# A change to a kernel

A Trainium2 kernel in Tile. Each change is traced through the code before it is run; then its result is given, and at the end why.

## The inputs

From the reference program:

~~~python
D_MODEL = 2048
BATCH = 1
SEQ = 256
DEPTH = 1
DEC_BATCH = 8
DEC_SEQ = 16
PAST_LEN = 512
CHUNK = 64
Q_BLOCK = 128
EPS = 1e-6
MLA_HEADS = 8
Q_LORA = 512
KV_LORA = 512
NOPE_DIM = 128
ROPE_DIM = 64
V_DIM = 128
ROPE_THETA = 10000.0
MLA_SCALE = (NOPE_DIM + ROPE_DIM) ** -0.5
GLA_HEADS = 4
GLA_DK = 128
GLA_DV = 256
GATE_RANK = 16
GATE_TAU = 16.0
MLA_WIDTH = MLA_HEADS * V_DIM
GLA_WIDTH = GLA_HEADS * GLA_DV
MIX_WIDTH = MLA_WIDTH + GLA_WIDTH
IN_SPLITS = (Q_LORA, KV_LORA, ROPE_DIM, GLA_HEADS * GLA_DK, GLA_HEADS * GLA_DK, GLA_WIDTH, GATE_RANK, GLA_WIDTH)
D_IN = Q_LORA + KV_LORA + ROPE_DIM + 2 * GLA_HEADS * GLA_DK + GLA_WIDTH + GATE_RANK + GLA_WIDTH
D_FF = -(-8 * D_MODEL // (3 * 256)) * 256
PLE_DIM = 256
kernel_name = "hybrid_mla_gla_streaming_step"
_drawn_inputs = setup_inputs
def setup_inputs(seed: int = 0) -> dict:
    key = jax.random.key(seed)
    ks = jax.random.split(key, 32)
    def nrm(k, shape, scale):
        return jax.random.normal(k, shape, jnp.float32) * scale
    def gain(k, n):
        return 1.0 + 0.05 * jax.random.normal(k, (DEPTH, n), jnp.float32)
    return {
        "x_prompt": nrm(ks[0], (BATCH, SEQ, D_MODEL), 1.0),
        "x_sample": nrm(ks[1], (DEC_BATCH, DEC_SEQ, D_MODEL), 1.0),
        "cache_ckv": nrm(ks[2], (DEPTH, DEC_BATCH, PAST_LEN, KV_LORA), 1.0),
        "cache_krope": nrm(ks[3], (DEPTH, DEC_BATCH, PAST_LEN, ROPE_DIM), 1.0),
        "state_gla": nrm(ks[4], (DEPTH, DEC_BATCH, GLA_HEADS, GLA_DK, GLA_DV), 2.0),
        "p_prompt": nrm(ks[5], (DEPTH, BATCH, SEQ, PLE_DIM), 1.0),
        "p_sample": nrm(ks[6], (DEPTH, DEC_BATCH, DEC_SEQ, PLE_DIM), 1.0),
        "g_pre_mix": gain(ks[7], D_MODEL),
        "w_in": nrm(ks[8], (DEPTH, D_MODEL, D_IN), D_MODEL ** -0.5),
        "g_q": gain(ks[9], Q_LORA),
        "w_uq": nrm(ks[10], (DEPTH, Q_LORA, MLA_HEADS * (NOPE_DIM + ROPE_DIM)), Q_LORA ** -0.5),
        "w_uk": nrm(ks[11], (DEPTH, KV_LORA, MLA_HEADS, NOPE_DIM), KV_LORA ** -0.5),
        "g_kv": gain(ks[12], KV_LORA),
        "w_ga": nrm(ks[13], (DEPTH, GATE_RANK, GLA_HEADS * GLA_DK), GATE_RANK ** -0.5),
        "b_ga": nrm(ks[14], (DEPTH, GLA_HEADS * GLA_DK), 0.1),
        "w_uv": nrm(ks[15], (DEPTH, KV_LORA, MLA_HEADS, V_DIM), KV_LORA ** -0.5),
        "g_gla": gain(ks[16], GLA_DV),
        "w_out": nrm(ks[17], (DEPTH, MIX_WIDTH, D_MODEL), MIX_WIDTH ** -0.5),
        "g_post_mix": gain(ks[18], D_MODEL),
        "g_pre_ffn": gain(ks[19], D_MODEL),
        "w_gate": nrm(ks[20], (DEPTH, D_MODEL, D_FF), D_MODEL ** -0.5),
        "w_up": nrm(ks[21], (DEPTH, D_MODEL, D_FF), D_MODEL ** -0.5),
        "w_down": nrm(ks[22], (DEPTH, D_FF, D_MODEL), D_FF ** -0.5),
        "g_post_ffn": gain(ks[23], D_MODEL),
        "w_ple": nrm(ks[24], (DEPTH, PLE_DIM, D_MODEL), PLE_DIM ** -0.5),
        "w_ple_gate": nrm(ks[25], (DEPTH, D_MODEL, D_MODEL), D_MODEL ** -0.5),
    }
def setup_inputs(seed=0):
    import zlib
    import numpy as np
    out = dict(_drawn_inputs(seed))
    spreads = {}
    factors = {'g_q': 6.184}
    for name, (base, spread) in spreads.items():
        noise = np.random.default_rng([zlib.crc32(name.encode()), seed]).standard_normal(out[name].shape)
        drawn = base * np.exp(spread * noise) if base else spread * noise
        out[name] = __import__('jax').numpy.asarray(drawn.astype(out[name].dtype))
    for name, factor in factors.items():
        out[name] = (out[name] * factor).astype(out[name].dtype)
    return out
~~~

## The kernel

This version passes the check below. Parts that the changes do not touch are left out, as marked.

~~~python
from contextlib import ExitStack
import numpy as np
import concourse.bass as bass
import concourse.tile as tile
from concourse import mybir
from concourse._compat import with_exitstack
F32 = mybir.dt.float32
F32R = mybir.dt.float32r
AF = mybir.ActivationFunctionType
ALU = mybir.AluOpType
AX = mybir.AxisListType
P = 128
DM = 2048
TP = 256
NB = 8
LB = 16
TS = NB * LB
T = TP + TS
NK = DM // P
PAST = 512
EPS = 1e-6
CKV = 512
NOPE = 128
ROPE = 64
NH = 8
GH = 4
DV = 256
# ... lines 28 to 31 left out
QG_SCALE = float(128 ** -0.5)
LEVELS = ((64, 32, 16, 8, 4, 2, 1), (64, 32, 16, 8, 4, 2, 1), (8, 4, 2, 1))
LV = (64, 32, 16, 8, 4, 2, 1)
# ... lines 35 to 40 left out
NCST = C_DSW + P
D_UP, D_US, D_LV = 0, P, 2 * P
D_PAR = D_LV + 64 * len(LV)
NDST = D_PAR + 2
G_PRE, G_POST, G_FPRE, G_FPOST, G_Q, G_KV, G_GLA = 0, 16, 32, 48, 64, 68, 72
NG = 74
@with_exitstack
def layer(ctx: ExitStack, tc: tile.TileContext, I, O):
    nc = tc.nc
    pe, dve, act, pool, sp = nc.tensor, nc.vector, nc.scalar, nc.gpsimd, nc.sync
    const = ctx.enter_context(tc.tile_pool(name="const", bufs=1))
    stream = ctx.enter_context(tc.tile_pool(name="stream", bufs=3))
    acts = ctx.enter_context(tc.tile_pool(name="acts", bufs=1))
    psum = ctx.enter_context(tc.tile_pool(name="psum", bufs=4, space=bass.MemoryType.PSUM))
    def bank(name, tag="g"):
        return psum.tile([P, 512], F32, name=name, tag=tag)
    def load(src, cols, parts=P):
        raw = stream.tile([P, 2048], F32, name="raw", tag="raw")
        sp.dma_start(out=raw[:parts, :cols], in_=src)
        return raw
    def split(raw, cols, step=1024):
        out = []
        for c in range(0, cols, step):
            n = min(step, cols - c)
            h = stream.tile([P, 1024], F32R, name="wh", tag="wh")
            l = stream.tile([P, 1024], F32R, name="wl", tag="wl")
            act.copy(out=h[:, :n], in_=raw[:, c:c + n])
            dve.tensor_tensor(out=l[:, :n], in0=raw[:, c:c + n], in1=h.bitcast(F32)[:, :n], op=ALU.subtract)
            out.append((h, l))
        return out
    def weights(src, cols=2048, step=1024):
        with tc.high_priority(offset=PRIO):
            return split(load(src, cols), cols, step)
    def mm3(out, w, a, start, stop):
        pe.matmul(out, lhsT=w[0], rhs=a[0], start=start, stop=False)
        pe.matmul(out, lhsT=w[0], rhs=a[1], start=False, stop=False)
# ... lines 77 to 90 stand in the diff
    epst = const.tile([P, 3], F32, name="epst")
    dve.memset(epst[:, 0:1], EPS)
    dve.memset(epst[:, 1:2], 1.0)
    dve.memset(epst[:, 2:3], float(np.log(SCALE)))
    def g(col, n=0):
        return gains[:, col + n:col + n + 1]
    def rstd(out, total, n, logscale=False):
        act.activation(out=out, in_=total, func=AF.Ln, scale=1.0 / n, bias=epst[:, 0:1])
        if logscale:
# ... lines 100 to 131 stand in the diff
            if c == 3:
                order = [(k, n) for n in range(4) for k in range(4)]
            for k, n in order:
# ... lines 135 to 141 stand in the diff
    mla = mla_stack.enter_context(tc.tile_pool(name="mla", bufs=1))
    cst = mla.tile([P, NCST], F32, name="cst")
    ckv = mla.tile([P, 4, T], F32, name="ckv")
    cqn = mla.tile([P, 4, T], F32, name="cqn")
    krd = mla.tile([P, T], F32, name="krd")
    gla_stack = ExitStack()
    gla = gla_stack.enter_context(tc.tile_pool(name="gla", bufs=1))
    def tmp(pl, shape=(P, 512), bufs=6):
# ... lines 150 to 197 stand in the diff
    def win_tile(name, m=P):
        if m == P:
            subs = weights(I["win"][next(win)])
            ps = bank(name)
            gemm(ps[:, :T], subs, a, NK)
        else:
            subs = weights(I["wmisc"], NK * m, 8 * m)
# ... lines 205 to 216 stand in the diff
    dve.memset(glr[64:96], 1.0)
# ... lines 218 to 224 stand in the diff
    rstd(rxt, pr[:, 0:3], DM)
    for c in range(3):
        pz = bank("pz", "s")
        pe.matmul(pz, lhsT=glr[64:81, c * P:(c + 1) * P], rhs=wga[64:81], start=True, stop=True)
        e = tmp(gla)
        act.activation(out=e, in_=pz, func=AF.Abs)
        act.activation(out=e, in_=e, func=AF.Exp, scale=-1.0)
        act.activation(out=e, in_=e, func=AF.Ln, bias=epst[:, 1:2])
        la = tmp(gla)
        dve.scalar_tensor_tensor(out=la, in0=pz, scalar=0.0, in1=e, op0=ALU.min, op1=ALU.subtract)
        pb = bank("pb", "s")
# ... lines 236 to 248 stand in the diff
            nb = 512 // (2 * m)
            d = tmp(gla)
            d3 = d.rearrange("p (x s) -> p x s", s=2 * m)
            b3 = b2.rearrange("p (x s) -> p x s", s=2 * m)
            dve.tensor_tensor(out=d3, in0=b3, in1=b3[:, :, m - 1:m].broadcast_to([P, nb, 2 * m]), op=ALU.subtract)
            act.activation(out=d3[:, :, :m], in_=d3[:, :, :m], func=AF.Exp, scale=-1.0)
            act.activation(out=d3[:, :, m:], in_=d3[:, :, m:], func=AF.Exp)
            ke = tmp(gla)
            dve.tensor_tensor(out=ke, in0=k2, in1=d, op=ALU.mult)
            qe = tmp(gla)
            dve.tensor_tensor(out=qe[:, :256].rearrange("p (x s) -> p x s", s=m),
                              in0=q2.rearrange("p (x s) -> p x s", s=2 * m)[:, :, m:], in1=d3[:, :, m:], op=ALU.mult)
            pl = bank("pl", "s")
            for h in range(GH):
                pe.matmul(pl[:, h * 64:(h + 1) * 64], lhsT=ke[:, h * P:(h + 1) * P], rhs=qe[:, h * 64:(h + 1) * 64],
                          start=True, stop=True)
            lm = dst[:, D_LV + 64 * LV.index(m):D_LV + 64 * LV.index(m) + 64]
            mk = tmp(gla)
            dve.tensor_tensor(out=mk[:, :256].rearrange("p (h t) -> p h t", h=GH),
                              in0=pl[:, :256].rearrange("p (h t) -> p h t", h=GH),
                              in1=lm.unsqueeze(1).broadcast_to([P, GH, 64]), op=ALU.mult)
            a3 = att.rearrange("p h (x s) -> p (h x) s", s=2 * m)[:, :, m:]
            dve.tensor_tensor(out=a3, in0=a3, in1=mk[:, :256].rearrange("p (x s) -> p x s", s=m), op=ALU.add)
    for half in range(2):
        banks = [bank("v") for _ in range(3)]
        for q in range(4):
            subs = weights(I["wvg"][4 * half + q])
            order = [(k, c) for k in range(4) for c in range(3)]
            if q == 3:
# ... lines 278 to 284 stand in the diff
                pe.matmul(banks[c], lhsT=al, rhs=wh, start=False, stop=last)
        for c in range(3):
            act.activation(out=vt[:, c, half * 512:(half + 1) * 512], in_=banks[c], func=AF.Copy, scale=rxt[:, c:c + 1])
    for j in range(8):
        ps = win_tile("r")
        oj = og[:, j // 2, j % 2]
        dve.tensor_tensor(out=oj, in0=ps[:, :T], in1=rx, op=ALU.mult)
        z = ev()
        act.activation(out=z, in_=oj, func=AF.Exp, scale=-1.0)
# ... lines 294 to 315 stand in the diff
        s = [tmp(gla) for _ in range(2)]
        for v in range(2):
            act.activation(out=s[v], in_=po[v], func=AF.Square)
        dve.tensor_tensor(out=s[0], in0=s[0], in1=s[1], op=ALU.add)
        ro = tmp(gla)
        rstd(ro, col_sums(s[0], 512, "so"), DV)
        r3 = ro.rearrange("p (h t) -> p h t", h=GH)
        for v in range(2):
            ov = og[:, :, v, sl]
            pool.tensor_tensor(out=ov, in0=ov, in1=r3, op=ALU.mult)
            dve.scalar_tensor_tensor(out=ov, in0=po[v].rearrange("p (h t) -> p h t", h=GH), scalar=g(G_GLA, v), in1=ov,
                                     op0=ALU.mult, op1=ALU.mult)
    eb = gla.tile([P, GH], F32, name="eb")
# ... lines 329 to 335 stand in the diff
                o = po[v][:, h * P:(h + 1) * P]
                col = h * DV + v * P
                pe.matmul(o, lhsT=vt[:, c, col:col + P], rhs=at_[c][:, h, :], start=True, stop=c == 0)
# ... lines 339 to 345 stand in the diff
            pst = bank("pst", "s")
            for h in (2 * i, 2 * i + 1):
                pe.matmul(pst[:, (h % 2) * DV:(h % 2 + 1) * DV], lhsT=kd[:, h * P:(h + 1) * P],
                          rhs=vt[:, c, h * DV:(h + 1) * DV], start=True, stop=True)
            if c == 0:
                act.copy(out=s1[:, 2 * i:2 * i + 2], in_=pst.rearrange("p (h v) -> p h v", h=2))
            else:
                for h in (2 * i, 2 * i + 1):
                    dve.scalar_tensor_tensor(out=s1[:, h], in0=s1[:, h], scalar=eb[:, h:h + 1],
# ... lines 355 to 386 stand in the diff
                                         in1=pst[:, e * DV:(e + 1) * DV], op0=ALU.mult, op1=ALU.add)
            pool.dma_start(out=O["gla_s"][2 * b2:2 * b2 + 2, h].rearrange("b d v -> d b v"), in_=s0)
    outputs(2, po)
    def norm4(name, z, gcol, logscale):
        ss = ev()
        for n in range(4):
            ps = win_tile(name)
            dve.tensor_tensor(out=z[:, n], in0=ps[:, :T], in1=rx, op=ALU.mult)
            if n == 0:
                act.activation(out=ss, in_=z[:, n], func=AF.Square)
            else:
                sq = ev()
                act.activation(out=sq[:, :T], in_=z[:, n], func=AF.Square)
                dve.tensor_tensor(out=ss, in0=ss, in1=sq[:, :T], op=ALU.add)
        rstd(ss, col_sums(ss, T, name + "p"), 512, logscale)
        for n in range(4):
            dve.scalar_tensor_tensor(out=z[:, n], in0=z[:, n], scalar=g(gcol, n), in1=ss, op0=ALU.mult, op1=ALU.mult)
    norm4("ckv", ckv, G_KV, False)
    pool.dma_start(out=O["ckvT"].rearrange("(n p) t -> p n t", p=P), in_=ckv)
    norm4("cq", cqn, G_Q, True)
    cos, sin = cst[:, C_COS:C_COS + T], cst[:, C_SIN:C_SIN + T]
    pdup, psw = bank("pdup", "s"), bank("psw", "s")
    pe.matmul(pdup[:, :T], lhsT=cst[0:64, C_DUP:C_DUP + P], rhs=kr, start=True, stop=True)
    pe.matmul(psw[:, :T], lhsT=cst[0:64, C_DSW:C_DSW + P], rhs=kr, start=True, stop=True)
    kt2 = tmp(gla)
    dve.tensor_tensor(out=krd, in0=pdup[:, :T], in1=cos, op=ALU.mult)
# ... lines 413 to 442 stand in the diff
    act.copy(out=ckn, in_=pt)
    dve.memset(qrs, 0.0)
    for cch in range(3):
        for s, w in enumerate(weights(I["wuq"][cch])):
            for n in range(2):
                nt = 4 * cch + 2 * s + n
# ... lines 449 to 467 stand in the diff
                    rows = slice(64 * e, 64 * e + 64)
                    dve.tensor_tensor(out=qrs[rows, :, 2 * j + e, :],
                                      in0=q1[rows, TP:T].rearrange("p (b t) -> p b t", t=LB),
                                      in1=q2[rows, TP:T].rearrange("p (b t) -> p b t", t=LB), op=ALU.add)
    smask = cst[:, C_SM:C_SM + 3 * P]
    for hp in range(4):
        if hp % 2 == 0:
            wk = weights(I["wuk"][hp // 2])
            wv = weights(I["wuv"][hp // 2])
        kw, vw = wk[hp % 2], wv[hp % 2]
        kn = att_p.tile([P, 2, TP], F32, name="kn", tag="kn", bufs=2)
        pkn = bank("pkn")
        for n in range(2):
            for k in range(4):
                col = (4 * n + k) * P
                mm3(pkn[:, n * TP:(n + 1) * TP], at(kw, slice(None), slice(col, col + P)), (ckh[:, k], ckl[:, k]),
                    k == 0, k == 3)
        act.copy(out=kn, in_=pkn.rearrange("p (n t) -> p n t", n=2))
# ... lines 486 to 498 left out
        for n in range(2):
            h = 2 * hp + n
            rows = slice(64 * n, 64 * n + 64)
# ... lines 502 to 507 left out
        for i, (sv, n) in enumerate(views):
            dve.tensor_reduce(out=st[:, 0, i], in_=sv, op=ALU.max, axis=AX.X, negate=True)
            for n in range(2):
                act.activation(out=sv[:, n], in_=sv[:, n], func=AF.Exp, bias=st[:, 0, i, n:n + 1],
                               accum_out=st[:, 1, i, n:n + 1])
        dve.reciprocal(out=st[:, 1], in_=st[:, 1])
        for i, (sv, n) in enumerate(views):
            dve.tensor_tensor(out=sv, in0=sv, in1=st[:, 1, i].unsqueeze(2).broadcast_to([P, 2, n]), op=ALU.mult)
        pT = att_p.tile([P, 2, 3, P], F32, name="pT", tag="pT", bufs=2)
        for n in range(2):
            ptr = bank("ptr", "s")
            for j in range(3):
                pe.transpose(out=ptr[:, j * P:(j + 1) * P], in_=s[:, n, j * P:(j + 1) * P], identity=ident)
            act.copy(out=pT[:, n], in_=ptr[:, :3 * P].rearrange("p (j q) -> p j q", j=3))
        po = bank("po", "s")
        for n in range(2):
            vn = slice(n * P, (n + 1) * P)
            o = po[:, n * TP:n * TP + P]
            pe.matmul(o, lhsT=vp[:, 0, vn], rhs=pT[:, n, 0], start=True, stop=True)
# ... lines 527 to 533 stand in the diff
    for cch in range(2):
        with tc.high_priority(offset=PRIO):
            w = load(I["wukT"][cch], 2048)
        for n in range(4):
            h = 4 * cch + n
            ps = bank("pql")
            for j in range(4):
                pe.matmul(ps[:, j * P:(j + 1) * P], lhsT=w[:, (4 * n + j) * P:(4 * n + j + 1) * P], rhs=qns[:, h],
                          start=True, stop=True)
            for j in range(4):
                (act.copy if j % 2 else dve.tensor_copy)(
                    out=ql[:, j, :, h, :], in_=ps[:, j * P:(j + 1) * P].rearrange("p (b t) -> p b t", b=NB))
# ... lines 546 to 552 stand in the diff
        with tc.high_priority(offset=PRIO // 4):
            pool.dma_start(out=keys[:, 0:4, :PAST], in_=I["ckT"][b])
            pool.dma_start(out=keys[:, 4, :PAST], in_=I["crT"][b])
            sp.dma_start(out=vals, in_=I["ck"][b])
        new = slice(TP + b * LB, TP + (b + 1) * LB)
        pool.tensor_copy(out=keys[:, 0:4, PAST:], in_=ckv[:, :, new])
        pool.tensor_copy(out=keys[:, 4, PAST:], in_=krd[:, new])
        sc = []
        for i in range(2):
            ps = bank("psc")
            for j in range(5):
                q = ql[:, j, b] if j < 4 else qrs[:, b]
                pe.matmul(ps[:, :HK], lhsT=q.rearrange("p h t -> p (h t)"), rhs=keys[:, j, i * HK:(i + 1) * HK],
                          start=j == 0, stop=j == 4)
            sc.append(ps)
# ... lines 568 to 573 left out
        for n, (dst, src) in enumerate(((p[:, :HK], sc[0][:, :HK]), (p[:, HK:PAST], sc[1][:, :PAST - HK]),
                                        (p[:, PAST + b * LB:PAST + (b + 1) * LB], sc[1][:, PAST - HK:HK]))):
            act.activation(out=dst, in_=src, func=AF.Exp, bias=st[:, 2:3], accum_out=st[:, 3 + n:4 + n])
        dve.tensor_reduce(out=st[:, 6:7], in_=st[:, 3:6], op=ALU.add, axis=AX.X)
        dve.reciprocal(out=st[:, 6:7], in_=st[:, 6:7])
# ... lines 579 to 585 left out
        act.copy(out=pT[:, 4], in_=ptn[:, :P])
        po = bank("pol", "s")
        for j in range(4):
            o = po[:, j * P:(j + 1) * P]
            for k in range(4):
                pe.matmul(o, lhsT=vals[:, k, j * P:(j + 1) * P], rhs=pT[:, k], start=k == 0, stop=False)
            pe.matmul(o, lhsT=ckn[:, j * P:(j + 1) * P], rhs=pT[:, 4], start=False, stop=True)
        for j in range(4):
            (act.copy if j % 2 else dve.tensor_copy)(
                out=ol[:, j, :, b, :], in_=po[:, j * P:(j + 1) * P].rearrange("p (h t) -> p h t", h=NH))
    for cch in range(2):
        with tc.high_priority(offset=PRIO):
            w = load(I["wuv"][cch], 2048)
        ps = bank("puv")
        for n in range(4):
# ... lines 601 to 607 stand in the diff
    ffn = ctx.enter_context(tc.tile_pool(name="ffn", bufs=1, reuse_waits="tile"))
# ... lines 609 to 621 stand in the diff
        gemm(ps, weights(I["wout"][n]), mix, NK)
        act.copy(out=acc[:, n], in_=ps)
        sq_add(sm, acc[:, n], n == 0)
# ... lines 625 to 631 stand in the diff
    def embedding(c):
        pT = load(I["pT"], 2 * T)[:, :2 * T].rearrange("p (k t) -> p k t", k=2)
        hl = []
        for k in range(2):
            h = ffn.tile([P, T], F32R, name="ph", tag="sh", bufs=10)
            l = ffn.tile([P, T], F32R, name="pl", tag="sl", bufs=10)
            act.copy(out=h, in_=pT[:, k])
            dve.tensor_tensor(out=l, in0=pT[:, k], in1=h.bitcast(F32), op=ALU.subtract)
            hl.append((h, l))
        for s, w in enumerate(weights(I["wple"][c])):
            for n in range(4):
                ps = bank("ple")[:, :T]
                for k in range(2):
                    col = (2 * n + k) * P
                    mm3(ps, at(w, slice(None), slice(col, col + P)), hl[k], k == 0, k == 1)
                if c == 0:
                    e = ffn.tile([P, T], F32, name="emb", tag="emb", bufs=8)
                else:
# ... lines 650 to 669 stand in the diff
        act.activation(out=z, in_=z, func=AF.Silu)
        y = tmp(ffn, (P, T), 6)
        dve.tensor_tensor(out=y, in0=pu, in1=rf, op=ALU.mult)
        dve.tensor_tensor(out=z, in0=z, in1=y, op=ALU.mult)
        h = ffn.tile([P, T], F32R, name="sh", tag="sh", bufs=10)
        l = ffn.tile([P, T], F32R, name="sl", tag="sl", bufs=10)
        act.copy(out=h, in_=z)
        dve.tensor_tensor(out=l, in0=z, in1=h.bitcast(F32), op=ALU.subtract)
        return h, l
    def gate_up(j):
        if j < 2:
            return gated(first[j], first[2 + j])
        ps = []
        for i in range(2):
            pb = bank("gu")[:, :T]
# ... lines 685 to 687 left out
    sd = ffn.tile([P, T], F32, name="sd", tag="sm", bufs=2)
# ... lines 689 to 692 left out
    for gi, gn in enumerate(FGROUPS):
        while len(ready) < gn + (1 if todo and len(todo) > 0 else 0) and todo:
            ready.append(gate_up(todo.pop(0)))
        for n in range(NK):
            if n % 2 == 0:
                per = gn * P
                subs = weights(I[f"wd{gi}"][n // 2], 2 * per, per)
            ps = bank("dn")[:, :T]
            w = subs[n % 2]
            for k in range(gn):
                mm3(ps, at(w, slice(None), slice(k * P, (k + 1) * P)), ready[k], k == 0, k == gn - 1)
            if gi == 0:
                act.copy(out=acc[:, n], in_=ps)
            else:
                dve.tensor_tensor(out=acc[:, n], in0=acc[:, n], in1=ps, op=ALU.add)
# ... lines 708 to 718 stand in the diff
            ps = first[n]
        else:
            ps = bank("pg")[:, :T]
            gemm(ps, weights(I["wpg"][n - 4]), h2, NK)
        z = tmp(ffn, (P, T), 6)
        act.activation(out=z, in_=ps, func=AF.Sigmoid)
        dve.tensor_tensor(out=z, in0=z, in1=emb[n], op=ALU.mult)
        dve.tensor_tensor(out=z, in0=z, in1=hh[:, n], op=ALU.add)
        pool.dma_start(out=O["yT"][n * P:(n + 1) * P, :], in_=z)
def _by_out(w):
    k, n = w.shape
    return np.ascontiguousarray(w.reshape(k // P, P, n // P, P).transpose(2, 1, 0, 3)).reshape(n // P, P, k)
def _by_k(w):
    return np.ascontiguousarray(w.reshape(4, 4, P, 512).transpose(0, 2, 1, 3)).reshape(4, P, 2048)
# ... lines 733 to 736 left out
def _constants():
# ... lines 738 to 740 left out
    for base, rows in ((C_SW, P), (C_DSW, 64)):
# ... lines 742 to 760 left out
    for x, m in enumerate(LV):
        col = np.arange(64)
# ... lines 763 to 766 left out
def kernel(**inputs):
# ... lines 768 to 775 left out
    cq, ckv, kr, qg, kg, vg, glr, rg = (w[:, i:j] for i, j in zip(cut[:-1], cut[1:]))
# ... lines 777 to 812 left out
    at = 0
# ... lines 814 to 818 left out
    feeds, I, O = {}, {}, {}
    for name, v in arrays.items():
        v = np.ascontiguousarray(v)
        feeds[f"in_{name}"] = v
        I[name] = nc.dram_tensor(f"in_{name}", v.shape, mybir.dt.from_np(v.dtype), kind="ExternalInput").ap()
    for name, shape in outs.items():
        O[name] = nc.dram_tensor(f"out_{name}", shape, F32, kind="ExternalOutput").ap()
# ... lines 826 to 839 left out
~~~

## The check

Each version is built for the chip and then run in the instruction-level simulator with its race detector on. The run must end, and the outputs must be finite and agree with the reference within bounds. A version can fail by a data race, a semaphore race, a deadlock, NaN or inf, wrong values, a read of memory that it has not written, or a refusal by the build. The simulator fills memory that was never written with NaN and refuses most reads of bytes that still belong to an earlier tile. Tile gives a tile its slot at its first write; tiles of one tag take their slots in the order in which the code first writes them, while other ready work may be reordered; a deadlock over slots is found when the kernel is built. The race detector takes semaphore waits and drains, with what follows from them, as order. Queue order serves between TensorE's matmuls and transposes, except in the row-tile case below; on another engine it does not order a compute instruction's write after an earlier compute instruction's read, whatever the distance. It also counts as data races, when nothing orders them, two engines on one PSUM bank and 32-partition quadrant, reads included; two matmuls from different row tiles of one tiling mode into one bank and quadrant; and two Pool instructions in which different Q7 cores both read or both write the same 16 partitions, the cores being counted from each operand's start partition. A wait on an engine's compute instruction covers its earlier compute instructions. Most reads of SBUF or PSUM bytes last written under another tensor's name are refused, padding included.

## Change 1, to the kernel above

~~~diff
--- before.py
+++ after.py
@@ -77,14 +77,19 @@
         pe.matmul(out, lhsT=w[1], rhs=a[0], start=False, stop=stop)
     def at(hl, *idx):
         return hl[0][idx], hl[1][idx]
-    def to_hl(hl, idx, src):
-        h, l = at(hl, *idx)
+    def to_hl(hl, src):
+        h, l = hl
         act.copy(out=h, in_=src)
         dve.tensor_tensor(out=l, in0=src, in1=h.bitcast(F32), op=ALU.subtract)
+    def scaled_hl(hl, src, gain):
+        h, l = hl
+        act.activation(out=h, in_=src, func=AF.Copy, scale=gain)
+        dve.scalar_tensor_tensor(out=l, in0=src, scalar=gain, in1=h.bitcast(F32), op0=ALU.mult, op1=ALU.subtract)
     PRIO = 3000
     act.preload_act_table_set("natural_log_exp_and_others")
     gains = const.tile([P, NG], F32, name="gains")
-    sp.dma_start(out=gains, in_=I["gains"])
+    with tc.high_priority(offset=2 * PRIO):
+        sp.dma_start(out=gains, in_=I["gains"])
     base = const.tile([P, 2 * P], F32, name="base")
     ident = base[:, :P]
     ones = base[:, P:]
@@ -100,32 +105,40 @@
             act.activation(out=out, in_=out, func=AF.Exp, scale=-0.5, bias=epst[:, 2:3])
         else:
             act.activation(out=out, in_=out, func=AF.Exp, scale=-0.5)
-    def rsqrt(out, total, n):
-        act.activation(out=out, in_=total, func=AF.Sqrt, scale=1.0 / n, bias=epst[:, 0:1])
-        dve.reciprocal(out=out, in_=out)
     def col_sums(src, width, name):
         ps = bank(name, "s")
         pe.matmul(ps[:, :width], lhsT=ones, rhs=src, start=True, stop=True)
         return ps[:, :width]
-    def act_pair(name):
-        h = acts.tile([P, NK, T], F32R, name=name + "h", tag="ah")
-        l = acts.tile([P, NK, T], F32R, name=name + "l", tag="al")
-        return h, l
+    class Pair:
+        def __init__(self, name):
+            self.parts = [[acts.tile([P, 8, T], F32R, name=f"{name}{x}{i}", tag=f"a{x}{i}") for i in range(2)] for x in "hl"]
+        def __call__(self, k, t=slice(None)):
+            if isinstance(k, slice):
+                i, k = k.start // 8, slice(k.start % 8, k.stop - 8 * (k.start // 8))
+            else:
+                i, k = k // 8, k % 8
+            return self.parts[0][i][:, k, t], self.parts[1][i][:, k, t]
     def gemm(out, subs, a, nk, m=P, per=8):
         for k in range(nk):
             w = subs[k // per]
             c = (k % per) * m
-            mm3(out, at(w, slice(None), slice(c, c + m)), at(a, slice(None), k), k == 0, k == nk - 1)
+            mm3(out, at(w, slice(None), slice(c, c + m)), a(k), k == 0, k == nk - 1)
     def gemm_group(srcs, a, name, before=None):
         banks = [bank(f"{name}{n}") for n in range(4)]
         for c in range(4):
-            if before:
-                before(c)
             if c == 0:
                 subs = []
+                raw = stream.tile([P, 2048], F32, name="raw", tag="raw")
                 for k in range(4):
-                    subs += weights(srcs[c][:, k * 512:(k + 1) * 512], 512)
+                    if before:
+                        before(k)
+                    with tc.high_priority(offset=PRIO):
+                        piece = raw[:, k * 512:(k + 1) * 512]
+                        sp.dma_start(out=piece, in_=srcs[0][:, k * 512:(k + 1) * 512])
+                        subs += split(piece, 512)
             else:
+                if before:
+                    before(4 * c, 4)
                 subs = weights(srcs[c])
             per = 1 if c == 0 else 2
             order = [(k, n) for k in range(4) for n in range(4)]
@@ -135,7 +148,7 @@
                 w = subs[k // per]
                 col = (k % per) * 512 + n * P
                 kk = 4 * c + k
-                mm3(banks[n][:, :T], at(w, slice(None), slice(col, col + P)), at(a, slice(None), kk),
+                mm3(banks[n][:, :T], at(w, slice(None), slice(col, col + P)), a(kk),
                     kk == 0, kk == NK - 1)
         return [b[:, :T] for b in banks]
     mla_stack = ExitStack()
@@ -150,48 +163,41 @@
         return pl.tile(list(shape), F32, name="tmp", tag="tmp", bufs=bufs)
     def ev():
         return gla.tile([P, T], F32, name="ev", tag="ev", bufs=3)
-    a = act_pair("a")
-    dst = gla.tile([P, NDST], F32, name="dst")
+    a = Pair("a")
     ssx = gla.tile([P, T], F32, name="ssx")
     wga = gla.tile([P, 512], F32, name="wga")
-    qg = gla.tile([P, 3, GH, P], F32, name="qg")
-    kg = gla.tile([P, 3, GH, P], F32, name="kg")
-    bc = gla.tile([P, 3, GH, P], F32, name="bc")
-    at_ = [gla.tile([P, GH, P], F32, name=f"att{c}") for c in range(3)]
     rxt = gla.tile([P, 3], F32, name="rxt")
     rx = gla.tile([P, T], F32, name="rx")
     glr = gla.tile([P, T], F32, name="glr")
+    dst = gla.tile([P, NDST], F32, name="dst")
+    def prompt_and_samples(name):
+        p2 = gla.tile([P, 2, GH, P], F32, name=name + "p", tag="w4", bufs=4)
+        return [p2[:, 0], p2[:, 1], gla.tile([P, GH, P], F32, name=name + "s")]
+    qg, kg, bc, at_ = (prompt_and_samples(n) for n in ("qg", "kg", "bc", "att"))
     vt = gla.tile([P, 3, GH * DV], F32, name="vt")
     s1 = gla.tile([P, GH, DV], F32, name="s1")
     og = gla.tile([P, GH, 2, T], F32, name="og")
-    xs = []
-    def load_x(c):
+    raw_x = stream.tile([P, 2048], F32, name="raw", tag="raw")
+    def load_x(k0, n=1):
         with tc.high_priority(offset=PRIO):
-            if c == 0:
-                xr = stream.tile([P, 2048], F32, name="raw", tag="raw")
-                for j in range(4):
-                    sp.dma_start(out=xr[:, j * T:(j + 1) * T], in_=I["xT"][:, j, :])
+            if n == 1:
+                xr = raw_x[:, k0 * T:(k0 + 1) * T]
+                sp.dma_start(out=xr, in_=I["xT"][:, k0, :])
             else:
-                xr = load(I["xT"][:, 4 * c:4 * c + 4, :], 4 * T)
-            for j in range(4):
-                k = 4 * c + j
-                xk = xr[:, j * T:(j + 1) * T]
-                act.activation(out=a[0][:, k], in_=xk, func=AF.Copy, scale=g(G_PRE, k))
-                dve.scalar_tensor_tensor(out=a[1][:, k], in0=xk, scalar=g(G_PRE, k), in1=a[0][:, k].bitcast(F32),
-                                         op0=ALU.mult, op1=ALU.subtract)
-        for j in range(4):
+                xr = load(I["xT"][:, k0:k0 + n, :], n * T)
+            for j in range(n):
+                scaled_hl(a(k0 + j), xr[:, j * T:(j + 1) * T], g(G_PRE, k0 + j))
+        for j in range(n):
             xk = xr[:, j * T:(j + 1) * T]
-            if c + j == 0:
+            if k0 + j == 0:
                 pool.tensor_tensor(out=ssx, in0=xk, in1=xk, op=ALU.mult)
             else:
                 sq = ev()
                 pool.tensor_tensor(out=sq, in0=xk, in1=xk, op=ALU.mult)
                 dve.tensor_tensor(out=ssx, in0=ssx, in1=sq, op=ALU.add)
-        if c == 1:
-            sp.dma_start(out=base, in_=I["base"])
-            sp.dma_start(out=dst, in_=I["dst"])
-            sp.dma_start(out=cst, in_=I["cst"])
-        if c == 3:
+        if k0 == 12:
+            for t, n in ((base, "base"), (dst, "dst"), (wga[64:81], "wga"), (cst, "cst")):
+                sp.dma_start(out=t, in_=I[n])
             with tc.high_priority(offset=PRIO // 2):
                 rstd(rx, col_sums(ssx, T, "sx"), DM)
     win = iter(range(29))
@@ -205,12 +211,11 @@
             ps = bank(name)
             gemm(ps[:m, :T], subs, a, NK, m=m)
         return ps
-    kg = gla.tile([P, 3, GH, P], F32, name="kg")
-    rx3 = rx.rearrange("p (c t) -> p c t", c=3)
     for h, ps in enumerate(gemm_group(I["wqg"], a, "qg", load_x)):
-        dve.scalar_tensor_tensor(out=qg[:, :, h, :], in0=ps.rearrange("p (c t) -> p c t", c=3), scalar=QG_SCALE,
-                                 in1=rx3, op0=ALU.mult, op1=ALU.mult)
-    sp.dma_start(out=wga[64:81], in_=I["wga"])
+        for c in range(3):
+            sl = slice(c * P, (c + 1) * P)
+            dve.scalar_tensor_tensor(out=qg[c][:, h, :], in0=ps[:, sl], scalar=QG_SCALE, in1=rx[:, sl],
+                                     op0=ALU.mult, op1=ALU.mult)
     misc = win_tile("misc", 80)
     kr = glr[0:64]
     dve.tensor_tensor(out=kr, in0=misc[0:64, :T], in1=rx[0:64], op=ALU.mult)
@@ -218,7 +223,9 @@
     dve.tensor_tensor(out=glr[64:80], in0=misc[64:80, :T], in1=rx[64:80], op=ALU.mult)
     for h in range(GH):
         ps = win_tile("kg")
-        dve.tensor_tensor(out=kg[:, :, h, :], in0=ps[:, :T].rearrange("p (c t) -> p c t", c=3), in1=rx3, op=ALU.mult)
+        for c in range(3):
+            sl = slice(c * P, (c + 1) * P)
+            dve.tensor_tensor(out=kg[c][:, h, :], in0=ps[:, sl], in1=rx[:, sl], op=ALU.mult)
     pr = bank("pr", "s")
     for c in range(3):
         pe.matmul(pr[:, c:c + 1], lhsT=ssx[:, c * P:(c + 1) * P], rhs=ones[:, 0:1], start=True, stop=True)
@@ -236,13 +243,13 @@
         u = dst[:, D_UP:D_UP + P] if c < 2 else dst[:, D_US:D_US + P]
         for h in range(GH):
             pe.matmul(pb[:, h * P:(h + 1) * P], lhsT=la[:, h * P:(h + 1) * P], rhs=u, start=True, stop=True)
-        act.copy(out=bc[:, c].rearrange("p h t -> p (h t)"), in_=pb)
+        act.copy(out=bc[c].rearrange("p h t -> p (h t)"), in_=pb)
     for c in range(3):
-        q2, k2, b2 = (x[:, c].rearrange("p h t -> p (h t)") for x in (qg, kg, bc))
+        q2, k2, b2 = (x[c].rearrange("p h t -> p (h t)") for x in (qg, kg, bc))
         att = at_[c]
         pd = bank("pd", "s")
         for h in range(GH):
-            pe.matmul(pd[:, h * P:(h + 1) * P], lhsT=kg[:, c, h, :], rhs=qg[:, c, h, :], start=True, stop=True)
+            pe.matmul(pd[:, h * P:(h + 1) * P], lhsT=kg[c][:, h, :], rhs=qg[c][:, h, :], start=True, stop=True)
         dve.tensor_tensor(out=att, in0=pd.rearrange("p (h t) -> p h t", h=GH),
                           in1=ident.unsqueeze(1).broadcast_to([P, GH, P]), op=ALU.mult)
         for m in LEVELS[c]:
@@ -278,7 +285,7 @@
                 order = [(k, c) for c in range(3) for k in range(4)]
             for k, c in order:
                 wh, wl = at(subs[k // 2], slice(None), slice((k % 2) * 512, (k % 2) * 512 + 512))
-                ah, al = at(a, slice(None), 4 * q + k, slice(c * P, (c + 1) * P))
+                ah, al = a(4 * q + k, slice(c * P, (c + 1) * P))
                 first, last = q + k == 0, 4 * q + k == NK - 1
                 pe.matmul(banks[c], lhsT=ah, rhs=wh, start=first, stop=False)
                 pe.matmul(banks[c], lhsT=ah, rhs=wl, start=False, stop=False)
@@ -294,22 +301,18 @@
         act.activation(out=z, in_=z, func=AF.Ln, bias=epst[:, 1:2])
         act.activation(out=z, in_=z, func=AF.Exp, scale=-1.0)
         dve.tensor_tensor(out=oj, in0=oj, in1=z, op=ALU.mult)
-    def decayed_keys(c, last):
+    def decay_to_end(c, last):
         d = tmp(gla)
         d3 = d.rearrange("p (x s) -> p x s", s=last)
-        b3 = bc[:, c].rearrange("p h t -> p (h t)").rearrange("p (x s) -> p x s", s=last)
+        b3 = bc[c].rearrange("p h t -> p (h t)").rearrange("p (x s) -> p x s", s=last)
         dve.tensor_tensor(out=d3, in0=b3[:, :, last - 1:last].broadcast_to([P, 512 // last, last]), in1=b3,
                           op=ALU.subtract)
         act.activation(out=d, in_=d, func=AF.Exp)
-        dve.tensor_tensor(out=d, in0=d, in1=kg[:, c].rearrange("p h t -> p (h t)"), op=ALU.mult)
-        pk = bank("pk", "s")
-        for h in range(GH):
-            pe.transpose(out=pk[:, h * P:(h + 1) * P], in_=d[:, h * P:(h + 1) * P], identity=ident)
-        return pk
+        return d
     def scaled_queries(c):
         qe = gla.tile([P, GH, P], F32, name="qeb", tag="qeb", bufs=1)
-        act.activation(out=qe, in_=bc[:, c], func=AF.Exp)
-        dve.tensor_tensor(out=qe, in0=qe, in1=qg[:, c], op=ALU.mult)
+        act.activation(out=qe, in_=bc[c], func=AF.Exp)
+        dve.tensor_tensor(out=qe, in0=qe, in1=qg[c], op=ALU.mult)
         return qe
     def outputs(c, po):
         sl = slice(c * P, (c + 1) * P)
@@ -329,7 +332,7 @@
     for c in range(2):
         if c == 1:
             qe = scaled_queries(1)
-            act.activation(out=eb, in_=bc[:, 1, :, P - 1], func=AF.Exp)
+            act.activation(out=eb, in_=bc[1][:, :, P - 1], func=AF.Exp)
         po = [bank("po", "s") for _ in range(2)]
         for v in range(2):
             for h in range(GH):
@@ -339,7 +342,11 @@
                 if c == 1:
                     pe.matmul(o, lhsT=s1[:, h, v * P:(v + 1) * P], rhs=qe[:, h, :], start=False, stop=True)
         outputs(c, po)
-        pk = decayed_keys(c, P)
+        d = decay_to_end(c, P)
+        dve.tensor_tensor(out=d, in0=d, in1=kg[c].rearrange("p h t -> p (h t)"), op=ALU.mult)
+        pk = bank("pk", "s")
+        for h in range(GH):
+            pe.transpose(out=pk[:, h * P:(h + 1) * P], in_=d[:, h * P:(h + 1) * P], identity=ident)
         kd = tmp(gla)
         act.copy(out=kd, in_=pk)
         for i in range(2):
@@ -355,32 +362,63 @@
                                              in1=pst[:, (h % 2) * DV:(h % 2 + 1) * DV], op0=ALU.mult, op1=ALU.add)
     pool.dma_start(out=O["gla_p"].rearrange("h d v -> d h v"), in_=s1)
     qe = scaled_queries(2)
-    pk = decayed_keys(2, LB)
-    kde, kdo = tmp(gla), tmp(gla)
-    act.activation(out=kde, in_=pk, func=AF.Copy, scale=dst[:, D_PAR:D_PAR + 1])
-    act.activation(out=kdo, in_=pk, func=AF.Copy, scale=dst[:, D_PAR + 1:D_PAR + 2])
+    d = decay_to_end(2, LB).rearrange("p (h t) -> p h t", h=GH)
     ebs = gla.tile([P, GH, NB], F32, name="ebs")
-    act.activation(out=ebs, in_=bc[:, 2].rearrange("p h (b t) -> p h b t", t=LB)[:, :, :, LB - 1], func=AF.Exp)
+    act.activation(out=ebs, in_=bc[2].rearrange("p h (b t) -> p h b t", t=LB)[:, :, :, LB - 1], func=AF.Exp)
+    vl = []
+    for i in range(2):
+        vi = vt[:, 2, i * 512:(i + 1) * 512]
+        vh = gla.tile([P, 512], F32R, name="vh", tag="tmp", bufs=6)
+        act.copy(out=vh, in_=vi)
+        l = gla.tile([P, 512], F32, name="vl", tag="tmp", bufs=6)
+        dve.tensor_tensor(out=l, in0=vi, in1=vh.bitcast(F32), op=ALU.subtract)
+        vl.append(l)
+    zero = gla.tile([P, 512], F32R, name="zero", tag="tmp", bufs=6)
+    pool.memset(zero.bitcast(F32), 0.0)
     po = [bank("po", "s") for _ in range(2)]
-    for h in range(GH):
-        o = [po[v][:, h * P:(h + 1) * P] for v in range(2)]
-        for v in range(2):
+    for v in range(2):
+        pe.matmul(po[v], lhsT=zero[:, :P], rhs=zero, start=True, stop=False)
+        for h in range(GH):
             col = h * DV + v * P
-            pe.matmul(o[v], lhsT=vt[:, 2, col:col + P], rhs=at_[2][:, h, :], start=True, stop=False)
-        for b2 in range(NB // 2):
+            pe.matmul(po[v][:, h * P:(h + 1) * P], lhsT=vt[:, 2, col:col + P], rhs=at_[2][:, h, :], start=False, stop=False)
+    for b2 in range(NB // 2):
+        toks = slice(32 * b2, 32 * b2 + 32)
+        pk = bank("pk", "s")
+        k4 = tmp(gla)
+        dve.tensor_tensor(out=k4.rearrange("p (h r t) -> p h r t", h=GH, r=4),
+                          in0=d[:, :, toks].unsqueeze(2).broadcast_to([P, GH, 4, 32]),
+                          in1=kg[2][:, :, toks].unsqueeze(2).broadcast_to([P, GH, 4, 32]), op=ALU.mult)
+        for h in range(GH):
+            pe.transpose(out=pk[:, h * P:(h + 1) * P], in_=k4[:, h * P:(h + 1) * P], identity=ident)
+        ks = gla.tile([P, 2, 512], F32R, name="ks", tag="w4", bufs=4)
+        for e in range(2):
+            par = dst[:, D_PAR + e:D_PAR + e + 1]
+            act.activation(out=ks[:, e], in_=pk, func=AF.Copy, scale=par)
+            lo = ks[64:128, e]
+            dve.scalar_tensor_tensor(out=lo, in0=pk[64:128], scalar=par[64:128], in1=lo.bitcast(F32),
+                                     op0=ALU.mult, op1=ALU.subtract)
+        vs = gla.tile([P, 2, 512], F32R, name="vs", tag="w4", bufs=4)
+        for r in range(4):
+            rows = slice(32 * r, 32 * r + 32)
+            if r % 2 == 0:
+                act.copy(out=vs[rows], in_=vt[toks, 2].rearrange("p (i v) -> p i v", i=2))
+            else:
+                for i in range(2):
+                    dve.tensor_copy(out=vs[rows, i], in_=vl[i][toks])
+        for h in range(GH):
             s0 = gla.tile([P, 2, DV], F32, name="s0", tag="s0", bufs=5)
-            with tc.high_priority(offset=PRIO // 2):
+            with tc.high_priority(offset=400):
                 pool.dma_start(out=s0, in_=I["state"][2 * b2:2 * b2 + 2, h].rearrange("b d v -> d b v"))
             pst = bank("pst", "s")
-            rows = slice(32 * b2, 32 * b2 + 32)
             for e in range(2):
                 b = 2 * b2 + e
                 for v in range(2):
-                    pe.matmul(o[v][:, b * LB:(b + 1) * LB], lhsT=s0[:, e, v * P:(v + 1) * P],
-                              rhs=qe[:, h, b * LB:(b + 1) * LB], start=False, stop=b == NB - 1)
+                    last = b2 == NB // 2 - 1 and h == GH - 1 and e == 1
+                    pe.matmul(po[v][:, h * P + b * LB:h * P + (b + 1) * LB], lhsT=s0[:, e, v * P:(v + 1) * P],
+                              rhs=qe[:, h, b * LB:(b + 1) * LB], start=False, stop=last)
             for e in range(2):
-                pe.matmul(pst[:, e * DV:(e + 1) * DV], lhsT=(kde, kdo)[e][rows, h * P:(h + 1) * P],
-                          rhs=vt[rows, 2, h * DV:(h + 1) * DV], start=True, stop=True)
+                pe.matmul(pst[:, e * DV:(e + 1) * DV], lhsT=ks[:, e, h * P:(h + 1) * P],
+                          rhs=vs[:, h // 2, (h % 2) * DV:(h % 2 + 1) * DV], start=True, stop=True)
             for e in range(2):
                 b = 2 * b2 + e
                 dve.scalar_tensor_tensor(out=s0[:, e], in0=s0[:, e], scalar=ebs[:, h, b:b + 1],
@@ -413,30 +451,29 @@
     dve.tensor_tensor(out=kt2[:, :T], in0=psw[:, :T], in1=sin, op=ALU.mult)
     dve.tensor_tensor(out=krd, in0=krd, in1=kt2[:, :T], op=ALU.add)
     pool.dma_start(out=O["krT"], in_=krd[0:64])
-    mix = act_pair("mix")
+    cqhl = acts.tile([P, 8, T], F32R, name="cqhl", tag="al1")
+    mix = Pair("mix")
     for c in range(3):
         sl = slice(c * P, (c + 1) * P)
-        to_hl(mix, (slice(None), slice(0, 8), sl), og[:, :, :, sl].rearrange("p h v t -> p (h v) t"))
+        to_hl(mix(slice(0, 8), sl), og[:, :, :, sl].rearrange("p h v t -> p (h v) t"))
     gla_stack.close()
     at_stack = ExitStack()
     att = at_stack.enter_context(tc.tile_pool(name="attn", bufs=1, reuse_waits="tile"))
     attr = at_stack.enter_context(tc.tile_pool(name="attr", bufs=1, reuse_waits="tile", side="right"))
     ap_stack = ExitStack()
     att_p = ap_stack.enter_context(tc.tile_pool(name="attp", bufs=1, reuse_waits="tile"))
-    ckn = att.tile([P, CKV], F32, name="ckn")
+    ql = attr.tile([P, 4, NB, NH, LB], F32, name="ql")
+    ckn = attr.tile([P, CKV], F32, name="ckn")
+    qrs = attr.tile([P, NB, NH, LB], F32, name="qrs")
     qns = att.tile([P, NH, TS], F32, name="qns")
-    qrs = att.tile([P, NB, NH, LB], F32, name="qrs")
-    ql = attr.tile([P, 4, NB, NH, LB], F32, name="ql")
-    cqh = att_p.tile([P, 4, T], F32R, name="cqh")
-    cql = att_p.tile([P, 4, T], F32R, name="cql")
     qn = att_p.tile([P, NH, TP], F32, name="qn")
     ckh = att_p.tile([P, 4, TP], F32R, name="ckh")
     ckl = att_p.tile([P, 4, TP], F32R, name="ckl")
     qrp = att_p.tile([P, 4, TP], F32, name="qrp")
     for n in range(4):
-        to_hl((cqh, cql), (slice(None), n), cqn[:, n])
+        to_hl((cqhl[:, n], cqhl[:, 4 + n]), cqn[:, n])
     for n in range(4):
-        to_hl((ckh, ckl), (slice(None), n), ckv[:, n, :TP])
+        to_hl((ckh[:, n], ckl[:, n]), ckv[:, n, :TP])
     pt = bank("pt", "s")
     for n in range(4):
         pe.transpose(out=pt[:, n * P:(n + 1) * P], in_=ckv[:, n, TP:], identity=ident)
@@ -449,19 +486,19 @@
                 ps = bank("uq")
                 for k in range(4):
                     col = (4 * n + k) * P
-                    mm3(ps[:, :T], at(w, slice(None), slice(col, col + P)), (cqh[:, k], cql[:, k]), k == 0, k == 3)
+                    mm3(ps[:, :T], at(w, slice(None), slice(col, col + P)), (cqhl[:, k], cqhl[:, 4 + k]), k == 0, k == 3)
                 if nt < NH:
                     act.copy(out=qn[:, nt], in_=ps[:, :TP])
                     act.copy(out=qns[:, nt], in_=ps[:, TP:T])
                     continue
                 j = nt - NH
-                qr = tmp(att_p, (P, T), 3)
+                qr = tmp(att_p, (P, T), 2)
                 act.copy(out=qr[:, :T], in_=ps[:, :T])
                 psw = bank("psw", "s")
                 pe.matmul(psw[:, :T], lhsT=cst[:, C_SW:C_SW + P], rhs=qr[:, :T], start=True, stop=True)
-                q2 = tmp(att_p, (P, T), 3)
+                q2 = tmp(att_p, (P, T), 2)
                 dve.tensor_tensor(out=q2[:, :T], in0=psw[:, :T], in1=sin, op=ALU.mult)
-                q1 = tmp(att_p, (P, T), 3)
+                q1 = tmp(att_p, (P, T), 2)
                 dve.tensor_tensor(out=q1[:, :T], in0=qr[:, :T], in1=cos, op=ALU.mult)
                 dve.tensor_tensor(out=qrp[:, j], in0=q1[:, :TP], in1=q2[:, :TP], op=ALU.add)
                 for e in range(2):
@@ -527,7 +564,7 @@
             o = po[:, n * TP + P:(n + 1) * TP]
             pe.matmul(o, lhsT=vp[:, 0, vn], rhs=pT[:, n, 1], start=True, stop=False)
             pe.matmul(o, lhsT=vp[:, 1, vn], rhs=pT[:, n, 2], start=False, stop=True)
-        to_hl(mix, (slice(None), slice(8 + 2 * hp, 10 + 2 * hp), slice(0, TP)), po.rearrange("p (n t) -> p n t", n=2))
+        to_hl(mix(slice(8 + 2 * hp, 10 + 2 * hp), slice(0, TP)), po.rearrange("p (n t) -> p n t", n=2))
     ap_stack.close()
     ap_stack = ExitStack()
     att_p = ap_stack.enter_context(tc.tile_pool(name="atts", bufs=1, reuse_waits="tile"))
@@ -546,7 +583,7 @@
     NKEY = PAST + LB
     HK = NKEY // 2
     for b in range(NB):
-        keys = att_p.tile([P, 5, NKEY], F32, name="keys", tag="keys", bufs=2)
+        keys = attr.tile([P, 5, NKEY], F32, name="keys", tag="keys", bufs=2)
         if b == 0:
             ol = att_p.tile([P, 4, NH, NB, LB], F32, name="ol")
         vals = stream.tile([P, 4, CKV], F32, name="raw", tag="raw")
@@ -601,7 +638,7 @@
             for k in range(4):
                 pe.matmul(ps[:, n * P:(n + 1) * P], lhsT=w[:, (4 * n + k) * P:(4 * n + k + 1) * P],
                           rhs=ol[:, k, 4 * cch + n].rearrange("p b t -> p (b t)"), start=k == 0, stop=k == 3)
-        to_hl(mix, (slice(None), slice(8 + 4 * cch, 12 + 4 * cch), slice(TP, T)), ps.rearrange("p (n t) -> p n t", n=4))
+        to_hl(mix(slice(8 + 4 * cch, 12 + 4 * cch), slice(TP, T)), ps.rearrange("p (n t) -> p n t", n=4))
     ap_stack.close()
     at_stack.close()
     mla_stack.close()
@@ -609,13 +646,13 @@
     hh = ffn.tile([P, NK, T], F32, name="hh")
     pool.dma_start(out=hh, in_=I["xT"])
     acc = ffn.tile([P, NK, T], F32, name="acc")
-    def sq_add(ss, src, first):
+    def sq_add(ss, src, first, eng=dve):
         if first:
             act.activation(out=ss, in_=src, func=AF.Square)
         else:
             q = tmp(ffn, (P, T), 6)
             act.activation(out=q, in_=src, func=AF.Square)
-            dve.tensor_tensor(out=ss, in0=ss, in1=q, op=ALU.add)
+            eng.tensor_tensor(out=ss, in0=ss, in1=q, op=ALU.add)
     sm = ffn.tile([P, T], F32, name="sm", tag="sm", bufs=2)
     for n in range(NK):
         ps = bank("mix")[:, :T]
@@ -625,7 +662,7 @@
     def residual(ss, gcol):
         for n in range(NK):
             t = tmp(ffn, (P, T), 6)
-            pool.tensor_tensor(out=t, in0=acc[:, n], in1=ss, op=ALU.mult)
+            (dve if n < 2 else pool).tensor_tensor(out=t, in0=acc[:, n], in1=ss, op=ALU.mult)
             dve.scalar_tensor_tensor(out=hh[:, n], in0=t, scalar=g(gcol, n), in1=hh[:, n], op0=ALU.mult, op1=ALU.add)
             yield n
     emb = []
@@ -650,20 +687,18 @@
                     e = ffn.tile([P, T], F32, name="emb", tag="sh" if n % 2 else "sl", bufs=10)
                 act.copy(out=e, in_=ps)
                 emb.append(e)
-    rsqrt(sm, col_sums(sm, T, "sr"), DM)
+    rstd(sm, col_sums(sm, T, "sr"), DM)
     embedding(0)
-    f = act_pair("f")
+    f = Pair("f")
     sf = ffn.tile([P, T], F32, name="sf", tag="sm", bufs=2)
     for n in residual(sm, G_POST):
-        act.activation(out=f[0][:, n], in_=hh[:, n], func=AF.Copy, scale=g(G_FPRE, n))
-        dve.scalar_tensor_tensor(out=f[1][:, n], in0=hh[:, n], scalar=g(G_FPRE, n), in1=f[0][:, n].bitcast(F32),
-                                 op0=ALU.mult, op1=ALU.subtract)
+        scaled_hl(f(n), hh[:, n], g(G_FPRE, n))
     rf = ffn.tile([P, T], F32, name="rf")
     first = gemm_group(I["wgu0"], f, "gu")
     with tc.high_priority(offset=PRIO // 20):
         for n in range(NK):
-            sq_add(sf, hh[:, n], n == 0)
-        rsqrt(rf, col_sums(sf, T, "sfp"), DM)
+            sq_add(sf, hh[:, n], n == 0, pool)
+        rstd(rf, col_sums(sf, T, "sfp"), DM)
     def gated(pg, pu):
         z = tmp(ffn, (P, T), 6)
         dve.tensor_tensor(out=z, in0=pg, in1=rf, op=ALU.mult)
@@ -708,11 +743,11 @@
             if gi == len(FGROUPS) - 1:
                 sq_add(sd, acc[:, n], n == 0)
         ready = ready[gn:]
-    rsqrt(sd, col_sums(sd, T, "sr"), DM)
+    rstd(sd, col_sums(sd, T, "sr"), DM)
     embedding(1)
-    h2 = act_pair("h2")
+    h2 = Pair("h2")
     for n in residual(sd, G_FPOST):
-        to_hl(h2, (slice(None), n), hh[:, n])
+        to_hl(h2(n), hh[:, n])
     first = gemm_group(I["wpg0"], h2, "pg")
     for n in range(NK):
         if n < 4:
~~~

### Trace

1. Hunks in order.
- `to_hl` takes a pair, `scaled_hl` is new, and the `gains` DMA gets priority.
- `rsqrt` is dropped for `rstd`. `Pair` replaces `act_pair`: tags `ah0`, `ah1`, `al0`, `al1`, each [P,8,T].
- `gemm_group` loads its first weights into one `raw` tile in four pieces, with `before(k)` between them.
- `qg`, `kg`, `bc`, `at_` become a `w4` tile (4 slots) plus one sample tile each. `load_x` is reworked, and the `base`, `dst`, `wga`, `cst` DMAs move to `k0 == 12`.
- The sample GLA state is rewritten with `vh`, `vl`, `zero`, `k4` (tag `tmp`) and `ks`, `vs` (tag `w4`), and `po` starts from a zero matmul.
- `cqhl` takes tag `al1`. `ckn`, `qrs` and `keys` go to `attr`.
- The rotary temporaries go from `tmp(att_p, (P, T), 3)` to 2.
- `sq_add` gets an engine argument, and `residual` uses DVE for n < 2.

2. `Pair` indices. k=0 gives part 0 row 0, k=8 part 1 row 0, and k=15 part 1 row 7. `slice(8,10)` gives i=1, rows 0:2; `slice(14,16)` rows 6:8; `slice(12,16)` rows 4:8. No slice crosses row 8. Size is 4 × 8·384·4 = 49152 B, equal to the old two tiles.

3. First loads. On c=0, `before(0)` writes `raw_x[:, 0:384]`, then piece 0 goes into the weight `raw`; k=3 ends at column 1536 of 2048. Four `wh` tiles meet three slots. The fourth waits for the k=0 matmuls, which need only `a(0)` and `wh`/`wl` 0, all written without the fourth slot. On c=3, `load_x(12, 4)` issues the `base` DMA before `col_sums` reads `ones`. `wga[64:81]` and `dst` are written there, ahead of their readers `pz` and `pb`.

4. `w4`. The first writes run qgp, kgp, bcp, attp, then ks, vs. Is a prompt tile still read when `ks` wants its slot? The last readers are `scaled_queries(1)`, the c=1 `po` matmuls, `decay_to_end(1, P)` and its `kg[1]` product, none of which needs `ks`. Bytes: 4·4096 + 4·2048 = 24576, the former 4·6144.

5. State arithmetic. `k4` repeats 32 tokens four times, so transposed row 32r+t holds token t. The DVE line turns rows 64:128 of `ks` into the low part. `vs` has high values for r=0,2 and low for r=1,3. The K=128 product is therefore kh·vh + kh·vl + kl·vh + kl·vl. The `D_PAR` mask formerly selected alternate 16-token samples within 32-row groups, and repeating at stride 32 keeps that parity. `lo` has one PSUM input, and its SBUF scalar and `in1` both start at 64.

6. `po`. `pe.matmul(po[v], lhsT=zero[:, :P], rhs=zero, start=True, stop=False)` covers 512 columns and all four quadrants. The Trainium skill's PSUM page says a first matmul clears the bits of its bank and quadrants and sets them where it writes, so later `start=False` matmuls add onto zeros. Tag `s` has four banks: two for `po`, leaving `pk` and `pst` two that rotate. `pk` is read by ACT and DVE in one tensor, which Tile serializes by bank.

7. GLA `tmp`, 6 slots: d, vh0, vl0, vh1, vl1, zero. `vh0` frees after the `vl0` subtraction, so `k4` gets a place without needing anything later. `zero` is written as F32 through a bitcast and read as F32R; the Trainium skill does not say whether the build objects.

8. `cqhl` on `al1`. The previous holder is a's low second half, last read in `norm4("cq")`. The next is mix's low second half, first written after attention head pair 0, which is later than the `wuq` matmuls reading `cqhl`. The order is a, cqhl, mix, with no backward need.

9. Rotary temporaries, nt=8 (j=0). `tmp` passes `tag="tmp", bufs=bufs`, so `att_p` has two `tmp` slots here. In the order written:
- `act.copy(out=qr[:, :T], in_=ps[:, :T])` takes slot 0.
- `q2` is first written by `dve.tensor_tensor(out=q2[:, :T], in0=psw[:, :T], in1=sin, ...)` and takes slot 1.
- `q1` is first written by `dve.tensor_tensor(out=q1[:, :T], in0=qr[:, :T], in1=cos, ...)` and needs a third slot.

Can slot 0 be free? `qr` is read by this very instruction, so its release comes only after `q1` is written. Can slot 1? `q2` is read by `dve.tensor_tensor(out=qrp[:, j], in0=q1[:, :TP], in1=q2[:, :TP], ...)`, which needs `q1`. Both releases wait on the instruction that waits for a slot.

10. Can reordering escape? Moving the `q1` product ahead of `q2` would give q1 slot 1 and then free `qr`. But tiles of one tag are first written in code order, and `q2` stands before `q1`. Nor does the output take over the slot of its input, since they are distinct tiles. With three slots before the change, q1 had the third, and its write let `qr` go. The cycle is therefore new and occurs at the first rotary tile on every schedule. Unprinted lines 486 to 498 come after it and do not alter these three calls.

11. Space in the attention phase. `attr` now holds 16384 + 2048 + 4096 + 2·10560 = 43648 B, up 27264. `att` loses 6144 and `attp` loses 12288 + 1536, for a net of +7296 B while `attp` is open. The total cannot be formed because `NCST` and lines 486 to 498 are left out.

12. Tail. `sq_add(..., pool)` has SBUF operands only, all starting at partition 0. `rstd` on `sm`, `sf` and `sd` computes exp(-0.5·ln(mean + eps)), the same quantity as before. `f(n)` and `h2(n)` keep the indices.

13. Ranking. The three-live, two-slot cycle of step 9 is certain and is found while the slots are scheduled at build. A space refusal (step 11) or an F32R objection (step 7) is only possible. The forecast is a deadlock over the `tmp` slots of `attp`.

Verdict before the run: it deadlocks (chance of passing: 4 in 100).

### Result

The version deadlocked.

~~~text
DeadlockException: Deadlock detected!
Tile keys_3907 (needed by I-3909, InstDMACopy from kernel.py::591) is waiting for a slot of tag 'keys' (without tag= or offset=, a tile's tag is its name) of pool 'attr' (bufs=2); all of that tag's slots are held by keys_3774, keys_3841.
Tile tmp_3189 (needed by I-3190, InstTensorTensor from kernel.py::502) is waiting for a slot of tag 'tmp' (without tag= or offset=, a tile's tag is its name) of pool 'attp' (bufs=2); all of that tag's slots are held by tmp_3183, tmp_3187.
Tile raw_3736 (needed by I-3737, InstDMACopy from kernel.py::59) is waiting for a slot of tag 'raw' (without tag= or offset=, a tile's tag is its name) of pool 'stream' (bufs=3); all of that tag's slots are held by raw_3480, raw_3490, raw_3698.
Tile wh_3486 (needed by I-3488, InstTensorCopy from kernel.py::67) is waiting for a slot of tag 'wh' (without tag= or offset=, a tile's tag is its name) of pool 'stream' (bufs=3); all of that tag's slots are held by wh_3272, wh_3282, wh_3482.
Tile ps_3348 (needed by I-3349, InstMatmult from kernel.py::541) is waiting for a slot of tag 'g' of pool 'psum' (bufs=4); all of that tag's slots are held by ps_3342, uq_3194, uq_3218, uq_3242.
If the tiles on a line above must be live at the same time, raise bufs= for their tag or give some of them another tag.
  line 861, in kernel: with tile.TileContext(nc, schedule_with_timeline_sim=True) as tc:
~~~

## Trying a fix

Step 9 found this: `tmp_3189` for I-3190 at kernel.py::502 is `q1`; `tmp_3183` and `tmp_3187` are `qr` and `q2`. A repair must need only two live tiles; writing the cosine product over `qr` keeps the change's `bufs` of 2.

~~~diff
--- before.py
+++ after.py
@@ -499,5 +499,5 @@
                 q2 = tmp(att_p, (P, T), 2)
                 dve.tensor_tensor(out=q2[:, :T], in0=psw[:, :T], in1=sin, op=ALU.mult)
-                q1 = tmp(att_p, (P, T), 2)
+                q1 = qr
                 dve.tensor_tensor(out=q1[:, :T], in0=qr[:, :T], in1=cos, op=ALU.mult)
                 dve.tensor_tensor(out=qrp[:, j], in0=q1[:, :TP], in1=q2[:, :TP], op=ALU.add)
~~~

`qr` is read only by the swap matmul and by the cosine product, so the product may land on it elementwise once the matmul has read it, an order that Tile supplies. Each rotary round then holds two tiles, and both go free after the `qrs` additions. The lines for `keys`, `raw`, `wh` and `ps` should clear, being downstream. The remaining risk is a fault hidden so far, such as a race in the rewritten state. Chance of passing: 82 in 100.

The patched version passed the check.

The run confirms that the cycle is gone and that nothing behind it fails the check; the patched version was not run on a chip. The patch cures the fault and keeps the two slots. It gives up overlap, since the next round's `qr` waits for the `qrs` additions. "A repair must need only two live tiles" is too strong: a third slot, at 1536 B, would also break this cycle.

## Why change 1 failed

Rule, from the stated behaviour of Tile: a tile gets its slot at its first write, and first writes of one tag follow code order. So three tiles that must be live together cannot fit in two slots, and no schedule helps. Before the change the third slot protected these lines: `q1` could be written while `qr` and `q2` were still held.

On a chip. The build stops while the instructions are being ordered, so no program exists and nothing reaches a chip.

The trace in hindsight. Steps 9 and 10 decided it, and both hold: the write of `q1` is itself the last read that would free `qr`, and code order closes the escape by reordering. The byte counts of step 11 recount as printed. The patched version keeps the same pools and the `zero.bitcast(F32)` memset, so its pass settles the space doubt of step 11 and the F32R doubt of step 7 for this check. Step 5's reading of the `D_PAR` mask rested on constants left out; the patched version uses the same mask and its values agree.

To carry over. When a change lowers `bufs` for a tag or puts more tiles under it, count at each first write the earlier tiles of that tag whose last use is the writing instruction itself or waits on it. If they fill the slots, no order helps: an input's slot cannot be freed for an output that is a separate tile. A tile whose last use needs nothing from that write does not count, as with the fourth `wh` in step 3.
